# A change to a kernel

A Trainium2 kernel in raw Bass. Each change is traced through the code before it is run; then its result is given, and at the end why.

## The inputs

From the reference program:

~~~python
D_MODEL = 1024
BATCH = 1
SEQ = 512
DEPTH = 4
CHUNK = 64
QBLOCK = 128
ROPE_THETA = 10000.0
EPS = 1e-6
N_MIXERS = 3
N_A = (DEPTH + 2) // 3
N_B = (DEPTH + 1) // 3
N_C = DEPTH // 3
A_WIDTH = D_MODEL
CONV_WIDTH = 3
B_HEADS = 16
B_HEAD_DIM = 64
B_WIDTH = B_HEADS * B_HEAD_DIM
IDX_HEADS = 8
IDX_DIM = 64
IDX_ROPE_DIM = 32
TOPK_MAX = 256
B_IN_COLS = 4 * B_WIDTH + IDX_HEADS * IDX_DIM + IDX_DIM + IDX_HEADS
C_HEADS = 16
C_Q_LORA = 384
C_KV_LORA = 256
C_NOPE = 64
C_ROPE = 32
C_V = 64
C_QK = C_NOPE + C_ROPE
C_WIDTH = C_HEADS * C_V
C_IN_COLS = C_Q_LORA + C_KV_LORA + C_ROPE + C_WIDTH
DEPTH_2 = 1
CTX_LEN = 256
GRID_W = 64
NA_HEADS = 8
HEAD_DIM = 64
NA_WIDTH = NA_HEADS * HEAD_DIM
NA_WIN_ROWS = 8
NA_WIN_COLS = 16
GM_GROUPS = 8
GM_CHUNK = 128
GM_WIDTH = D_MODEL // 2
GM_GROUP_DIM = GM_WIDTH // GM_GROUPS
PEER_HEADS = 8
PEER_N_KEYS = 128
PEER_EXPERTS = PEER_N_KEYS * PEER_N_KEYS
PEER_TOPK = 16
PEER_QDIM = 256
PEER_HALF = PEER_QDIM // 2
PEER_BLOCK = 128
def setup_inputs(seed=0):
    out = dict(first_inputs(seed))
    for name, value in second_inputs(seed + 1).items():
        if name != "x":
            out[name + "_2"] = value
    return out
def setup_inputs(seed=0):
    import zlib
    import numpy as np
    out = dict(_drawn_inputs(seed))
    spreads = {}
    factors = {'a_conv_b': 2.838,
     'b_norm': 4.298,
     'b_q_norm': 8.0,
     'b_k_norm': 8.0,
     'c_norm': 8.0,
     'c_q_lat_norm': 8.0,
     'c_kv_lat_norm': 8.0,
     'c_q_norm': 8.0,
     'c_k_norm': 8.0,
     'ctx_2': 8.0,
     'c_ctx_2': 5.755,
     'ada_b_2': 4.896,
     'norm1_g_2': 28.963,
     'norm2_g_2': 200.0,
     'na_rpb_2': 200.0,
     'gm_ln_g_2': 200.0,
     'gm_bs_2': 64.0,
     'w_proj_a_2': 3.868,
     'final_g_2': 180.287,
     'peer_u_2': 2.773}
    for name, (base, spread) in spreads.items():
        noise = np.random.default_rng([zlib.crc32(name.encode()), seed]).standard_normal(out[name].shape)
        drawn = base * np.exp(spread * noise) if base else spread * noise
        out[name] = __import__('jax').numpy.asarray(drawn.astype(out[name].dtype))
    for name, factor in factors.items():
        out[name] = (out[name] * factor).astype(out[name].dtype)
    return out
~~~

## The kernel

This version passes the check below. Parts that the changes do not touch are left out, as marked.

~~~python
import concourse.bass as bass
from concourse import mybir
from contextlib import ExitStack
P = 128
D = 1024
S = 512
KT = D // P
NT = S // P
SLOT = 4096
NEG = -1.0e30
TAKEN = -3.0e38
EPS = 1e-6
# ... lines 13 to 26 left out
STREAM = [("a_in0", 8), ("a_out0", 2), ("b_idx", 2), ("b_in", 8), ("b_out", 2),
          ("c_lat", 2), ("c_uq", 4), ("c_uk", 2), ("c_z", 2), ("c_uv", 2), ("ada", 12), ("c_out", 2),
# ... lines 29 to 41 left out
CHUNK = {}
_n = 0
for _name, _k in CHUNKS:
    CHUNK[_name] = _n
    _n += _k
MEET_D = 3
LOADS = [(name, m) for name, k in STREAM[:[s[0] for s in STREAM].index("peer")] for m in range(k)]
def load_after(moved, place):
    LOADS.remove(moved)
    LOADS.insert(LOADS.index(place) + 1, moved)
# ... lines 52 to 58 stand in the diff
AT = {slot: n for n, slot in enumerate(LOADS)}
WORDS = {("b_idx", 1): 576, ("c_lat", 0): 3328, ("c_lat", 1): 2048}
WORDS.update({(name, m): 1024 for name in ("c_uk", "c_uv") for m in range(2)})
WORDS.update({("c_uq", m): 1152 for m in range(4)})
def ring_at(name, m):
    names = [s[0] for s in STREAM]
    i = names.index(name)
    while m >= STREAM[i][1]:
        m -= STREAM[i][1]
        i += 1
    return AT[names[i], m]
# ... lines 70 to 87 left out
for _name, _k in [("ident", 128), ("ones", 128), ("diag", 128), ("inv32", 32), ("inv16", 16), ("iota", 128),
# ... lines 89 to 94 left out
def build(nc, wstream, cols_d, const_d, rows_d, pos_d, x_d, ctx_d, rpb_d, ws_d, out_d):
# ... lines 96 to 104 left out
    with ExitStack() as ctx:
# ... lines 106 to 109 left out
        ring = sb("ring", [P, 2, SLOT])
# ... lines 111 to 121 left out
        ada = sb("ada", [P, 2, 48])
        small = sb("small", [P, 512])
        WORK = 32900
        def rounded(name, at, *shape):
            with ExitStack() as under:
                if at:
                    under.enter_context(nc.sbuf_tensor("under_" + name, [P, at], f32))
# ... lines 129 to 140 left out
        bank = ctx.enter_context(nc.psum_tensor("bank", [P, 8, 512], f32))
        def area(at, *shape):
            n = 1
            for k in shape:
                n *= k
            assert at + n <= WORK, (at, n)
            flat = work[:, at:at + n]
            if len(shape) == 1:
                return flat
            names = "abcd"[:len(shape)]
            return flat.rearrange("p (" + " ".join(names) + ") -> p " + " ".join(names),
                                  **{k: v for k, v in zip(names, shape)})
# ... lines 153 to 156 left out
        ident, ones, diag, eps = cst("ident"), cst("ones"), cst("diag"), cst("eps")
        slot_full = [sem("slot_full0"), sem("slot_full1")]
        slot_used = [sem("slot_used0"), sem("slot_used1")]
# ... lines 160 to 165 left out
        def signal(name):
            if name not in sems:
                sems[name] = sem(name)
            return sems[name]
# ... lines 170 to 190 left out
        def alone(eng):
            eng.sem_inc(passed, 1)
# ... lines 193 to 239 left out
        class Attention:
            def __init__(self, at, p_at, dim, group, ahead, q, k, v, z, bias, scale, tag):
                self.dim, self.group, self.ahead = dim, group, ahead
                self.rounded = {"b": b_out_rounded, "c": c_out_rounded}[tag]
                self.q, self.k, self.v, self.z, self.bias, self.scale, self.tag = q, k, v, z, bias, scale, tag
# ... lines 245 to 248 left out
                self.qF = area(at, 2, S)
                self.kF = area(at + 1024, 2, S)
                self.pT = area(at + 2048, 2, S)
# ... lines 252 to 260 left out
                h = n // NT
                if self.group == 1:
                    return x[0:self.dim, h % 2, :]
                return x[64 * (h % 2):64 * (h % 2) + 64, h // 2 % 2, :]
            def unit_at(self, n):
                w = (n + 6) // self.unit_steps
                return w if (n + 6) % self.unit_steps == 0 and w < self.units else None
        b_att = Attention(B_FREE, 16384, 64, 2, 3,
                          lambda t, w: B_QK[:, t, w * P:(w + 1) * P],
                          lambda t, w: B_QK[:, t, 1024 + w * P:1024 + (w + 1) * P],
                          lambda t, h: B_V[:, t, h * 64:(h + 1) * 64],
# ... lines 272 to 277 stand in the diff
                          lambda t, h: C_VT[:, t, h * 64:(h + 1) * 64],
                          C_Z, lambda qt, n: C_MASK[:, S - n:S], C_QK ** -0.5, "c")
        GV_TAKEN = 26
        D_QF = area(0, 4, S)
        D_KF = area(2048, 4, S + CTX)
        D_VR = area(5120, NT, S)
        D_MASK = area(7168, 3, 32)
        D_GU = area(8192, NT, S)
        D_GV = area(10240, NT, S)
        D_SGA = area(12288, KT, S)
# ... lines 288 to 302 left out
        silu_c = small[:, 480:496]
# ... lines 304 to 338 left out
        def _(sp):
# ... lines 340 to 343 left out
            for n, (name, m) in enumerate(LOADS):
                if n >= 2:
                    sp.wait_ge(slot_used[n % 2], n // 2)
                k = WORDS.get((name, m), SLOT)
                sp.dma_start(ring[:, n % 2, 0:k], wstream[FIRST[name] + m][:, 0:k]).then_inc(slot_full[n % 2], 16)
# ... lines 349 to 361 left out
            for s in range(2 * U_SLOTS):
                p, v = s % 2, s - U_SLOTS
                sp.wait_ge(slot_used[p], (peer + s) // 2)
                if v < 0:
                    sp.dma_start(ring[:, p, :], wstream[peer + 16 * (s // 8) + s % 8]).then_inc(slot_full[p], 16)
                else:
                    at = peer + 16 * (v // 8) + 8
                    sp.dma_start(ring[:, p, :].rearrange("p (k n) -> p k n", k=KT),
                                 wstream[at:at + KT].rearrange("k p n -> p k n")[:, :, v % 8 * 512:v % 8 * 512 + 512])\
                        .then_inc(slot_full[p], 16)
# ... lines 372 to 375 left out
            for p in range(2):
                sp.wait_ge(slot_full[p], (peer // 2 + U_SLOTS) * 16)
# ... lines 378 to 384 left out
        def _(pe):
            meet = Meeting(pe)
            pe.wait_ge(loaded, 80)
            def slot_view(p, k, n):
                return ring[:, p, 0:k * n].rearrange("q (k n) -> q k n", k=k)
            def begin_slot(p, turn):
                pe.wait_ge(slot_full[p], turn * 16 + 16)
            def modulation(m, b):
                n = AT["ada", m]
                begin_slot(n % 2, n // 2)
                pe.wait_ge(signal("silu_c"), 1)
                if m:
                    pe.wait_ge(signal("ada_taken"), m)
                sc = silu_c.rearrange("p (k s) -> p k s", s=2)
                w = slot_view(n % 2, KT, 512)
                for k in range(KT):
                    mm = pe.matmul(bank[0:2, b, :], sc[:, k, :], w[:, k, :], start=(k == 0), stop=(k == KT - 1))
                mm.then_inc(slot_used[n % 2], 1)
            def turn_modulation(m, b, row):
                pe.wait_ge(signal("ada_row"), m + 1)
                for j in range(4):
                    mm = pe.transpose(bank[:, b, 2 * j:2 * j + 2], row[:, j * P:(j + 1) * P], ident[0:2, 0:2])
                mm.then_inc(signal("ada_turned"), 1)
            def norm(tag):
                if tag in FILL:
                    pe.wait_ge(signal("residual_added"), KT * (NORMS.index(tag) - 1) + 6)
                    modulation(FILL[tag], 5)
                sq, done, turn = signal("norm_squared"), signal("norm_summed"), NORMS.index(tag)
                if tag in FUSED:
                    pe.wait_ge(signal("norm_added"), turn)
                    pe.matmul(bank[:, 0, :], ones, squares[:, 0, :], start=True, stop=True).then_inc(done, 1)
                else:
                    for k in range(KT):
                        pe.wait_ge(sq, KT * turn + k + 1)
                        mm = pe.matmul(bank[:, 0, :], ones, hF[:, k, :], start=(k == 0), stop=(k == KT - 1))
                    mm.then_inc(done, 1)
                if tag in FILL:
                    turn_modulation(FILL[tag], 5, FILL_ROW)
                    pe.wait_ge(signal("ada_taken"), FILL[tag] + 1)
# ... lines 424 to 533 left out
            def attention(a, modulated=()):
# ... lines 535 to 558 left out
                    for kt in range(n % NT + 1):
                        mm = pe.transpose(bank[:, 4 + n % 2, kt * P:(kt + 1) * P],
                                          a.p[:, n % NT, kt * P:(kt + 1) * P], ident)
                    mm.then_inc(p_turned, 1)
                def values(n):
                    h, qt = n // NT, n % NT
                    pe.wait_ge(p_moved, n + 1)
                    if qt == 0 and h >= 2:
                        pe.wait_ge(o_taken, h - 1)
                    for kt in range(qt + 1):
# ... lines 569 to 574 stand in the diff
                    if a.unit_at(n) is not None:
                        turn_qk(a.unit_at(n))
                    if n == -1:
                        for first_steps in range(a.ahead):
                            scores(first_steps)
                    if n >= 0:
# ... lines 581 to 590 stand in the diff
                pe.wait_ge(signal("lat_scaled"), 1)
                for k in range(5):
                    c0 = k * P if k < 3 else C_Q_LORA + C_ROPE + (k - 3) * P
                    if k == 4:
                        pe.wait_ge(signal("c_z_by_act"), 1)
                    for t in range(NT):
                        mm = pe.transpose(bank[:, (4 + k) % 8, t * P:(t + 1) * P], C_LAT[:, t, c0:c0 + P], ident)
                    mm.then_inc(turned, 1)
            def gate_chunk(c, b):
                w = chunk_parts(c, KT, P)
# ... lines 601 to 646 left out
            def norm_context():
                sq, done = signal("ctx_squared"), signal("ctx_summed")
                pe.wait_ge(signal("conv_convolved"), 16)
                for k in range(KT):
                    pe.wait_ge(sq, k + 1)
                    mm = pe.matmul(bank[:, 4, 0:CTX], ones, D_HC[:, k, :], start=(k == 0), stop=(k == KT - 1))
                mm.then_inc(done, 1)
            def project_many(name, groups, normed=None):
                ready, taken = signal(name + "_ready"), signal(name + "_taken")
                for g, (m, last, width, parts) in enumerate(groups):
# ... lines 657 to 662 left out
                    pairs = parts(ring[:, p, :])
# ... lines 664 to 667 left out
                    mm.then_inc(slot_used[p] if last else ready, 1)
# ... lines 669 to 824 left out
            def in_groups():
                out = []
                def add(m, parts, last):
# ... lines 828 to 830 left out
                for j in range(4):
                    add(0, one(512, lambda w, k, j=j: wk(w, k, j * P, P), lambda k: hF[:, k, :]), j == 3)
                for j in range(4):
                    add(1, one(512, lambda w, k, j=j: wk(w, k, j * P, P), lambda k: hF[:, k, :]), False)
                for j in range(4):
                    add(1, one(CTX, lambda w, k, j=j: wk(w, k, j * P, P), lambda k: D_HC[:, k, :]), j == 3)
                for m in (2, 3, 4):
                    for t in range(NT):
                        add(m, (512, lambda w, t=t: [(hF[:, k, t * P:(t + 1) * P], wk(w, k, 0, 512))
                                                     for k in range(KT)]), t == 3 and m > 2)
                    if m == 2:
                        for t in range(2):
                            add(m, (512, lambda w, t=t: [(D_HC[:, k, t * P:(t + 1) * P], wk(w, k, 0, 512))
                                                         for k in range(KT)]), t == 1)
                for m in (5, 6, 7, 8):
                    for j in range(4):
                        add(m, one(512, lambda w, k, j=j: wk(w, k, j * P, P), lambda k: hF[:, k, :]), j == 3)
# ... lines 848 to 855 left out
            def key_scores():
                p = AT["d_keys", 0] % 2
                begin_slot(p, AT["d_keys", 0] // 2)
                ready, taken = signal("ks_ready"), signal("ks_taken")
                for g in range(16):
# ... lines 861 to 863 left out
                    for j in range(4):
                        hp = 4 * hq + j
                        mm = pe.matmul(bank[:, g % 8, j * P:(j + 1) * P], R_Q[:, hp, t * P:(t + 1) * P],
                                       ring[:, p, hp * P:(hp + 1) * P], start=True, stop=True)
                    mm.then_inc(ready if g < 15 else slot_used[p], 1)
# ... lines 869 to 880 left out
            attention(b_att)
# ... lines 882 to 885 left out
            attention(c_att, ADA_BESIDE)
# ... lines 887 to 903 left out
        def _(act):
# ... lines 905 to 912 left out
            def norm(tag):
# ... lines 914 to 921 left out
                act.activation(rs[:, 0, :], bank[:, 0, :], ACT.Sqrt, scale=1.0 / D, bias=eps).then_inc(root, 1)
# ... lines 923 to 926 left out
                if tag in ("d1", "d2"):
                    c, before = (0, 0) if tag == "d1" else (24, KT)
                    for k in range(KT):
                        act.wait_ge(signal("norm_scaled"), before + k + 1)
                        act.activation(hF[:, k, :], hF[:, k, :], ACT.Identity, bias=ada[:, 0, c + k:c + k + 1])\
# ... lines 932 to 934 left out
            def round_tile(stage, k, out, x, ready, count):
                act.wait_ge(signal(ready), count)
                act.activation(out, x, ACT.Copy).then_inc(signal("rounded"), 1)
# ... lines 938 to 942 left out
            def conv_in(name):
# ... lines 944 to 946 left out
                def round_y(m):
                    act.wait_ge(done, before + m + 1)
                    act.activation(rest[:, m, :], work_y[:, m, :], ACT.Copy).then_inc(signal("rounded"), 1)
                def body(i):
                    for p in range(2):
# ... lines 952 to 955 left out
                        act.activation(conv_c[:, p, :], bank[:, 4 * p, :], ACT.Copy).then_inc(gate_c, 1)
# ... lines 957 to 964 left out
            def take_tokens(name, dst, widths, flip=0):
                ready, by_act = signal(name + "_ready"), signal(name + "_by_act")
                for m, width in enumerate(widths):
                    for t in (0, 1):
                        act.wait_ge(ready, 3 * m + t + 1)
                        act.activation(*shaped(dst(m, t), bank[:, 4 * ((half(name, m) + flip) % 2) + t, 0:width]),
                                       ACT.Copy).then_inc(by_act, 1)
            def take_alone(name, dst, widths, per, flip=0):
                ready, by_act = signal(name + "_ready"), signal(name + "_by_act")
                for m, width in enumerate(widths):
                    for t in range(NT):
# ... lines 976 to 979 left out
                        act.activation(*shaped(dst(m, t), bank[:, 4 * ((half(name, m) + flip) % 2) + t, 0:width]),
                                       ACT.Copy).then_inc(by_act, 1)
# ... lines 982 to 985 left out
            def take_b(i, dst, column):
                ready, by_act = signal("b_in_ready"), signal("b_in_by_act")
                for p in range(2):
                    for t in range(NT):
# ... lines 990 to 993 left out
                        act.activation(dst[:, t, ds(column + p * 512, 512)], bank[:, 4 * p + t, :], ACT.Copy)\
# ... lines 995 to 1003 left out
            def head_roots(before, sums, dim):
                act.wait_ge(signal("heads_summed"), before + 1)
                act.activation(sums, sums, ACT.Sqrt, scale=1.0 / dim, bias=eps).then_inc(signal("heads_root"), 1)
            def index_scores():
                turned, taken = signal("idx_turned"), signal("idx_turn_taken")
                scored, relued, added = signal("idx_scored"), signal("idx_relued"), signal("idx_added")
                for h in range(IDX_HEADS + 1):
                    act.wait_ge(turned, h + 1)
                    act.activation(idx_q[0:64, h, :] if h < IDX_HEADS else idx_k[0:64, :], bank[0:64, h % 2, :],
                                   ACT.Copy).then_inc(taken, 1)
                for n in range(3 * IDX_HEADS):
                    qt = 1 + n // IDX_HEADS
                    act.wait_ge(scored, n + 1)
                    if n >= 2:
# ... lines 1018 to 1024 stand in the diff
                width = a.dim * a.group
                def move_qk(w):
                    for i, (b, x) in enumerate(((2, a.qF), (3, a.kF))):
                        act.wait_ge(turned, 2 * w + i + 1)
                        act.activation(x[0:width, w % 2, :], bank[0:width, b, :], ACT.Copy).then_inc(moved, 1)
                def exps(n):
                    u, qt, size = n // NT % 2, n % NT, (n % NT + 1) * P
                    act.wait_ge(shifted, n + 1)
                    act.activation(a.p[:, qt, 0:size], a.p[:, qt, 0:size], ACT.Exp, scale=a.row_scale(n),
                                   bias=a.nm[:, u, qt:qt + 1],
                                   accum_out=a.sum[:, u, qt:qt + 1]).then_inc(weighed, 1)
                def move(n):
                    size = (n % NT + 1) * P
                    act.wait_ge(p_turned, n + 1)
                    if n >= 2:
                        act.wait_ge(summed, n - 1)
                    act.activation(a.pT[:, n % 2, 0:size], bank[:, 4 + n % 2, 0:size], ACT.Copy).then_inc(p_moved, 1)
                def round_o(k):
                    act.wait_ge(signal(a.tag + "_o_taken"), 2 * k + 2)
                    act.activation(a.rounded[:, k, :], hF[:, k, :], ACT.Copy).then_inc(signal("rounded"), 1)
                for n in range(-6, a.steps):
                    if n >= 0 and n + a.ahead - 1 < a.steps:
                        exps(n + a.ahead - 1)
                    if n >= 0:
                        move(n)
                    if a.unit_at(n) is not None:
                        move_qk(a.unit_at(n))
                    if n == -1:
                        for first_steps in range(a.ahead - 1):
# ... lines 1054 to 1059 stand in the diff
                act.wait_ge(signal("c_lat_by_act"), 4)
                act.wait_ge(signal("c_lat_by_dve"), 4)
                for t in range(NT):
                    act.activation(area(C_FREE, C_Q_LORA), C_LAT[:, t, 0:C_Q_LORA], ACT.Square,
                                   accum_out=lat_st[:, 0, t:t + 1])
                    ins = act.activation(area(C_FREE + 512, C_KV_LORA), C_LAT[:, t, 416:672], ACT.Square,
                                         accum_out=lat_st[:, 1, t:t + 1])
                    order(ins)
                act.activation(lat_st[:, 0, :], lat_st[:, 0, :], ACT.Sqrt, scale=1.0 / C_Q_LORA, bias=eps)
                act.activation(lat_st[:, 1, :], lat_st[:, 1, :], ACT.Sqrt, scale=1.0 / C_KV_LORA, bias=eps)\
                    .then_inc(squared, 1)
            def round_latents():
                for k in range(5):
                    act.wait_ge(signal("lat_turned"), k + 1)
                    gain = col("q_lat", k) if k < 3 else col("kv_lat", k - 3)
                    act.activation(lat_rounded[:, k, :], bank[:, (4 + k) % 8, :], ACT.Copy, scale=gain)\
                        .then_inc(signal("rounded"), 1)
            def norm_context():
# ... lines 1078 to 1082 left out
                act.activation(rs[:, 0, 0:CTX], bank[:, 4, 0:CTX], ACT.Sqrt, scale=1.0 / D, bias=eps).then_inc(root, 1)
            def spread():
# ... lines 1085 to 1088 left out
                act.activation(ln_st[:, 2, 0:4], ln_st[:, 1, 0:4], ACT.Sqrt, scale=1.0 / 512, bias=eps)\
                    .then_inc(signal("vn_root"), 1)
            def take_many(name, takes):
                ready, taken = signal(name + "_ready"), signal(name + "_taken")
                made = 0
                for g, (m, last, dst, func) in enumerate(takes):
                    n = ring_at(name, m)
                    if last:
                        act.wait_ge(slot_used[n % 2], n // 2 + 1)
# ... lines 1098 to 1108 left out
            def in_takes():
                out = [(0, j == 3, D_QF[:, j, :].rearrange("p (t r c) -> p t r c", t=NT, r=8), ACT.Copy)
                       for j in range(4)]
                out += [(1, False, D_KF[:, j, 0:S], ACT.Copy) for j in range(4)]
                out += [(1, j == 3, D_KF[:, j, S:S + CTX], ACT.Copy) for j in range(4)]
                out += [(2, False, D_VR[:, t, :], ACT.Copy) for t in range(NT)]
                out += [(2, t == 1, D_V[:, 8 + t, :], ACT.Copy) for t in range(2)]
# ... lines 1116 to 1120 left out
            def neighbourhood():
                weighed, turned, moved = signal("n_weighed"), signal("n_p_turned"), signal("n_p_moved")
                shifted, summed = signal("n_shifted"), signal("n_summed")
                def exps(n):
# ... lines 1125 to 1127 left out
                    act.activation(D_P[:, n % 3, :], D_P[:, n % 3, :], ACT.Exp, scale=0.125,
                                   bias=st[:, 2, qt:qt + 1], accum_out=st[:, 3, qt:qt + 1]).then_inc(weighed, 1)
                def move(n):
# ... lines 1131 to 1133 left out
                    act.activation(D_PT[:, n % 3, :], bank[:, 3 + n % 3, :], ACT.Copy).then_inc(moved, 1)
# ... lines 1135 to 1142 left out
            def split_hi(turn, p):
                act.wait_ge(slot_full[p], FIRST["peer"] // 2 * 16 + turn * 16 + 16)
                if not first(turn):
                    act.wait_ge(signal(f"split_used{p}"), turn)
                act.activation(SPLIT[:, p, 0, :], ring[:, p, :], ACT.Copy).then_inc(signal("split_hi"), 1)
            def key_scores():
                ready, taken = signal("ks_ready"), signal("ks_taken")
                n = AT["d_keys", 0]
                for g in range(16):
# ... lines 1152 to 1154 left out
                    else:
                        act.wait_ge(slot_used[n % 2], n // 2 + 1)
                    act.activation(R_S[:, t, 4 * hq:4 * hq + 4, :].rearrange("p a k -> p (a k)"),
                                   bank[:, g % 8, :], ACT.Copy).then_inc(taken, 1)
                    if g == 11:
                        split_hi(0, 0)
            def hidden_units():
# ... lines 1162 to 1164 left out
                def keep_gates(i, p, j):
# ... lines 1166 to 1168 left out
                    for x in range(2):
                        g = 2 * j + x
                        act.wait_ge(gated, 8 * chunk + g + 1)
                        act.activation(G_STAGE[:, p, :, 4 * g:4 * g + 4],
                                       bank[:, 4 + g % 4, :].rearrange("p (t r) -> p r t", t=4), ACT.Copy).then_inc(kept, 1)
# ... lines 1174 to 1205 left out
                for c in range(3):
                    act.wait_ge(signal("choice_turned"), c + 1)
                    act.activation(E_T[:, c, :], bank[:, 4 + c, :], ACT.Copy).then_inc(signal("choice_moved"), 1)
# ... lines 1209 to 1214 left out
            def outputs():
                used, w_made, w_hi = [signal("split_used0"), signal("split_used1")], signal("w_made"), signal("w_hi_made")
                def weights(i, p):
                    if not first(i):
                        act.wait_ge(used[p], U_SLOTS // 2 + i)
                    for j in range(ROWS_S):
                        act.wait_ge(w_made, 8 * i + 4 * p + j + 1)
                        act.activation(W[:, 4 * p + j, 0, :], hF[:, 4 * p + j, :], ACT.Copy).then_inc(w_hi, 1)
# ... lines 1223 to 1231 left out
            act.activation(silu_c, col("c", 0, 16), ACT.Silu).then_inc(signal("silu_c"), 1)
# ... lines 1233 to 1248 left out
            attention(b_att)
# ... lines 1250 to 1255 left out
            take_tokens("c_uk", uk_dst, [512] * 2, 1)
            act.wait_ge(signal("c_uk_by_act"), 4)
            act.wait_ge(signal("c_uk_by_dve"), 4)
            act.wait_ge(signal("kr_spread"), 1)
            square_heads(lambda t: C_QKT[:, t, 16:32, :].rearrange("p h d -> p (h d)"), head_sq_c[0:1], 2)
            head_roots(2, small[:, 64:128], C_QK)
            take_alone("c_uq", uq_dst, [384] * 4, 2, 1)
            act.wait_ge(signal("c_uq_by_act"), 16)
            square_heads(lambda t: C_QKT[:, t, 0:16, :].rearrange("p h d -> p (h d)"), head_sq_c, 3)
            take_gate("c_z", "c_z1", C_Z, [(4 + j, 4 + j) for j in range(4)])
# ... lines 1266 to 1272 stand in the diff
            conv_in("a_in1")
            norm_context()
            norm("d1")
            take_many("d_q", in_takes())
            meet()
            neighbourhood()
            meet()
            norm("d2")
            take_many("d_wq", [(m, j == 3, R_Q[:, 4 * m + j, :], ACT.Copy) for m in range(4) for j in range(4)])
            key_scores()
# ... lines 1283 to 1286 left out
        def _(dve):
# ... lines 1288 to 1291 left out
            def tables():
# ... lines 1293 to 1295 left out
                for n, at, c0 in ((32, "inv32", 0), (16, "inv16", 2)):
                    ang, turns, tmp = (area(2048 * j + 1024 * (n == 16), NT, n) for j in range(3))
                    for t in range(NT):
                        order(v.tensor_scalar(ang[:, t, :], cst(at), posf[:, t:t + 1], None, ALU.mult))
                    order(v.tensor_scalar(turns, ang, float(1 / (2 * 3.141592653589793)), None, ALU.mult))
                    order(v.tensor_scalar(turns, turns, magic, None, ALU.add))
# ... lines 1302 to 1309 left out
                    v.tensor_scalar(trig[:, c0, :, 0:n], tmp, -1.0, 1.5707963267948966, ALU.mult, ALU.add)\
# ... lines 1311 to 1314 left out
            def norm(tag, gain, ready=None):
                if tag in FILL:
                    take_row(FILL[tag], 5, FILL_ROW)
                    take_modulation(FILL[tag], 5)
                if tag == "d2":
                    order(v.scalar_tensor_tensor(out=A2, in0=ada[:, 0, 32:40], scalar=1.0,
                                                 in1=col("norm2", 0, 8), op0=ALU.add, op1=ALU.mult))
# ... lines 1322 to 1336 left out
            def conv_in(name, j):
# ... lines 1338 to 1346 left out
                def body(i):
                    for p in range(2):
# ... lines 1349 to 1356 left out
                        order(v.tensor_scalar(y, u[:, 2:514], tap[2], cols[:, ds(b0 + m, 1)], ALU.mult, ALU.add))
                        order(v.scalar_tensor_tensor(out=y, in0=u[:, 1:513], scalar=tap[1], in1=y,
                                                     op0=ALU.mult, op1=ALU.add))
                        order(v.scalar_tensor_tensor(out=y, in0=u[:, 0:512], scalar=tap[0], in1=y,
                                                     op0=ALU.mult, op1=ALU.add))
# ... lines 1362 to 1369 left out
            def add_square(tag, k):
                dve.wait_ge(signal("norm_squared"), KT * NORMS.index(tag) + k + 1)
                if k:
                    ins = v.tensor_tensor(squares[:, 0, :], squares[:, 0, :], squares[:, k, :], ALU.add)
# ... lines 1374 to 1377 left out
            def add_residual(name, tag):
                for m in range(2):
                    p = half(name, m)
                    for j in range(4):
                        k = 4 * m + j
                        dve.wait_ge(signal("parts_used"), CHUNK[name] + k + 1)
                        v.tensor_tensor(xF[:, k, :], xF[:, k, :], bank[:, 4 * p + j, :], ALU.add)\
# ... lines 1385 to 1398 left out
            def rope(x, half, c, *tmp):
# ... lines 1400 to 1410 left out
                order(v.tensor_tensor(x2, t[2], t[3], ALU.add))
# ... lines 1412 to 1418 left out
            def head_sums(sq, before, at):
                squared, reduced = signal("heads_squared"), signal("heads_reduced")
                for t in range(NT):
                    dve.wait_ge(squared, NT * before + t + 1)
                    v.reduce_sum(small[:, at + 16 * t:at + 16 * t + 16],
                                 sq(t).rearrange("p (h d) -> p h d", h=16), AX).then_inc(reduced, 1)
                dve.wait_ge(reduced, NT * before + NT)
                dve.sem_inc(signal("heads_summed"), 1)
            def head_roots(before, at, scale=None):
                dve.wait_ge(signal("heads_root"), before + 1)
                order(v.reciprocal(small[:, 128 + at:192 + at], small[:, at:at + 64]))
                if scale is not None:
                    order(v.tensor_scalar(small[:, 128 + at:192 + at], small[:, 128 + at:192 + at], scale, None, ALU.mult))
            def times_roots(x, at, dim, gain=None):
                for t in range(NT):
                    r = small[:, 128 + at + 16 * t:128 + at + 16 * t + 16]
                    order(v.tensor_tensor(x(t), x(t), r.rearrange("p (h a) -> p h a", a=1)
                                          .broadcast_to([P, 16, dim]), ALU.mult))
            def index_scores():
                relued, added = signal("idx_relued"), signal("idx_added")
                for n in range(3 * IDX_HEADS):
# ... lines 1440 to 1445 left out
                    else:
                        ins = v.scalar_tensor_tensor(out=idx_score[:, qt - 1, 0:w], in0=idx_rel[:, n % 2, 0:w],
                                                     scalar=wi, in1=idx_score[:, qt - 1, 0:w],
                                                     op0=ALU.mult, op1=ALU.add)
                    ins.then_inc(added, 1)
                    dve.wait_ge(added, n + 1)
                for qt in range(1, NT):
                    s = idx_score[:, qt - 1, qt * P:(qt + 1) * P]
                    ins = v.tensor_tensor(s, s, diag, ALU.add)
# ... lines 1455 to 1469 left out
            def attention(a, modulated=()):
# ... lines 1471 to 1473 left out
                def bias(n):
# ... lines 1475 to 1478 left out
                    v.tensor_tensor_reduce(out=a.p[:, qt, 0:size], in0=bank[:, a.score_banks[n % a.ahead], 0:size],
                                           in1=a.bias(qt, size), scale=1.0, scalar=-3.0e38, op0=ALU.add,
# ... lines 1481 to 1484 left out
                def scale(n):
# ... lines 1486 to 1494 left out
                        .then_inc(o_taken, 1)
                def rest_o(k):
                    take_rest(a.tag + "_out", k, rest[:, k, :], hF[:, k, :], a.rounded[:, k, :])
                for first_steps in range(a.ahead):
                    bias(first_steps)
                    if first_steps:
                        scale(first_steps - 1)
                for n in range(a.steps):
                    h = n // NT
                    if n % NT == 1 and h >= 1:
# ... lines 1505 to 1518 stand in the diff
                dve.wait_ge(signal("lat_sq"), 1)
                order(v.reciprocal(lat_st, lat_st))
                for t in range(NT):
                    for j, (a, b) in enumerate(((0, 384), (416, 672))):
                        ins = v.tensor_scalar(C_LAT[:, t, a:b], C_LAT[:, t, a:b], lat_st[:, j, t:t + 1], None, ALU.mult)
                order(ins)
                dve.sem_inc(signal("lat_scaled"), 1)
                for t in range(NT):
                    ins = v.tensor_copy(C_QKT[:, t, 16:32, C_NOPE:C_QK],
                                        C_LAT[:, t, C_Q_LORA:C_Q_LORA + C_ROPE].rearrange("p (a d) -> p a d", a=1)
# ... lines 1529 to 1536 left out
            def take_row(m, b, row):
                n = AT["ada", m]
                dve.wait_ge(slot_used[n % 2], n // 2 + 1)
                v.tensor_copy(row, bank[0:2, b, :]).then_inc(signal("ada_row"), 1)
            def take_modulation(m, b):
                b0 = COLS["ada_b"][0]
                dve.wait_ge(signal("ada_turned"), m + 1)
                v.tensor_tensor(ada[:, :, ds(4 * m, 4)], bank[:, b, 0:8].rearrange("p (j s) -> p s j", s=2),
                                cols[:, ds(b0 + 4 * m, 4)].rearrange("p (a j) -> p a j", a=1)
                                .broadcast_to([P, 2, 4]), ALU.add).then_inc(signal("ada_taken"), 1)
            def modulated_gains():
                for s in range(2):
                    order(v.scalar_tensor_tensor(out=A1[:, s, :], in0=ada[:, s, 8:16], scalar=1.0,
                                                 in1=col("norm1", 0, 8), op0=ALU.add, op1=ALU.mult))
            def norm_context():
# ... lines 1552 to 1557 left out
                for k in range(KT):
                    v.tensor_scalar(D_HC[:, k, :], D_HC[:, k, :], ada[:, 1, k:k + 1], None, ALU.add)
            def spatial():
# ... lines 1561 to 1565 left out
                for t in range(NT):
                    ins = v.tensor_scalar(D_GV[:, t, :], D_GV[:, t, :], ln_st[:, 0, t:t + 1], None, ALU.add)
# ... lines 1568 to 1575 left out
                for g in range(GROUPS):
                    dve.wait_ge(signal("gm_mixed"), g + 1)
                    u = D_GU[:, :, g * 64:(g + 1) * 64]
                    v.scalar_tensor_tensor(out=u, in0=bank[:, g, 0:256].rearrange("p (n d) -> p n d", n=NT),
                                           scalar=col("gm_bs", g), in1=u, op0=ALU.add, op1=ALU.mult)
                meet()
            def neighbourhood():
# ... lines 1583 to 1585 left out
                def scale(n):
# ... lines 1587 to 1597 left out
                def bias(n):
# ... lines 1599 to 1605 left out
                    order(v.tensor_tensor_reduce(out=D_P[:, n % 3, :], in0=bank[:, n % 3, :],
                                                 in1=D_BIAS[:, h % 2, BIAS_OF[qt], :], scale=1.0,
                                                 scalar=-3.0e38, op0=ALU.add, op1=ALU.max,
# ... lines 1609 to 1617 left out
                for n in range(last):
                    scale(n)
# ... lines 1620 to 1625 left out
            def merge():
                ready = signal("d_pa_ready")
                taken = signal("d_pa_taken")
                for m, gate_ in ((0, D_SGA), (1, D_SGB)):
                    n_slot = AT[("d_pa", "d_pb")[m], 0]
                    for n in range(8):
                        if n < 7:
                            dve.wait_ge(ready, 7 * m + n + 1)
                        else:
                            dve.wait_ge(slot_used[n_slot % 2], n_slot // 2 + 1)
                        v.tensor_tensor(gate_[:, n, :], gate_[:, n, :], bank[:, n, :], ALU.mult).then_inc(taken, 1)
                dve.wait_ge(taken, 16)
                v.tensor_tensor(D_M, D_SGA, D_SGB, ALU.add)
                meet()
            def add_gated():
                ready = signal("d_out_ready")
                for g in range(8):
                    n = AT["d_out", g // 4]
                    if g % 4 < 3:
                        dve.wait_ge(ready, 3 * (g // 4) + g % 4 + 1)
                    else:
                        dve.wait_ge(slot_used[n % 2], n // 2 + 1)
                    v.scalar_tensor_tensor(out=xF[:, g, :], in0=bank[:, g, :], scalar=ada[:, 0, 16 + g:17 + g],
                                           in1=xF[:, g, :], op0=ALU.mult, op1=ALU.add)\
# ... lines 1650 to 1666 left out
            def routing():
# ... lines 1668 to 1671 left out
                for t in range(NT):
# ... lines 1673 to 1679 left out
                    ins = v.tensor_tensor(R_CAND[:, :, 0:16], sv[:, :, 0, 0:1].broadcast_to([P, 8, 16]),
                                          sv[:, :, 1, :], ALU.add)
                    for h in range(PEER_HEADS):
                        ins = v.tensor_tensor(
                            R_CAND[:, h, 16:136].rearrange("p (i j) -> p i j", i=15),
                            sv[:, h, 0, 1:16].rearrange("p (i a) -> p i a", a=1).broadcast_to([P, 15, 8]),
                            sv[:, h, 1, 0:8].rearrange("p (a j) -> p a j", a=1).broadcast_to([P, 15, 8]), ALU.add)
# ... lines 1687 to 1694 left out
                    order(v.tensor_tensor(R_RF[:, 1, :], R_RF[:, 1, :], R_COL8, ALU.add))
# ... lines 1696 to 1739 left out
            def outputs():
# ... lines 1741 to 1758 left out
                for k in range(KT):
                    dve.wait_ge(signal("v_summed"), k + 1)
                    v.scalar_tensor_tensor(out=xF[:, k, :], in0=bank[:, k, :], scalar=ada[:, 0, 40 + k:41 + k],
                                           in1=xF[:, k, :], op0=ALU.mult, op1=ALU.add).then_inc(signal("v_added"), 1)
# ... lines 1763 to 1779 left out
            dve.sem_inc(signal("idx_rotated"), 1)
            index_scores()
            selection()
            for part in range(2):
# ... lines 1784 to 1789 left out
                if part == 1:
                    head_roots(0, 0, b_att.scale)
# ... lines 1792 to 1794 left out
            attention(b_att)
# ... lines 1796 to 1806 left out
            for part in (1, 0):
# ... lines 1808 to 1811 left out
                head_roots(3 - part, 64 * part, None if part else c_att.scale)
# ... lines 1813 to 1821 left out
            attention(c_att, ADA_BESIDE)
# ... lines 1823 to 1840 left out
        def _(pool):
# ... lines 1842 to 1852 left out
            def neighbourhood_operands():
# ... lines 1854 to 1877 left out
                for h in range(NA_HEADS):
                    if h == 1:
                        pool.wait_ge(stage_over, 3 * MEET_D)
                    pool.wait_ge(rpb_in, 3 * 16 * (h + 1))
                    for v in range(3):
                        b = D_BIAS[:, h % 2, v, 0:256].rearrange("p (k c) -> p k c", c=32)
                        ins = g.tensor_tensor(b, b, D_MASK[:, v, :].rearrange("p (a c) -> p a c", a=1)
                                              .broadcast_to([P, 8, 32]), ALU.add)
                    order(ins)
                    g.tensor_scalar(D_BIAS[:, h % 2, :, 0:256], D_BIAS[:, h % 2, :, 0:256], 8.0, None, ALU.mult)\
                        .then_inc(bias_made, 1)
                    if h + 1 < NA_HEADS:
# ... lines 1890 to 1895 stand in the diff
                    order(g.tensor_copy(H_SPLIT[:, k, 0, :], hF[:, k, :]))
                    g.tensor_tensor(H_SPLIT[:, k, 1, :], hF[:, k, :], H_SPLIT[:, k, 0, :], ALU.subtract)\
                        .then_inc(signal("h_split"), 1)
            def split_lo():
                hi, lo = signal("split_hi"), signal("split_lo")
                with pool.Fori(0, U_SLOTS) as i:
                    for p in range(2):
                        pool.wait_ge(hi, 2 * i + p + 1)
                        nc.gpsimd.tensor_tensor(SPLIT[:, p, 1, :], ring[:, p, :], SPLIT[:, p, 0, :],
                                                ALU.subtract).then_inc(lo, 1)
                        pool.wait_ge(lo, 2 * i + p + 1)
                        pool.sem_inc(slot_used[p], 1)
            def weight_parts(name, slots, k_tiles, width, tokens=0, m0=0, c0=0, chunk=None):
                made, hi, used = signal("parts_made"), signal("parts_hi"), signal("parts_used")
                g, c = nc.gpsimd, CHUNK[chunk or name] + c0
                for m in range(m0, m0 + slots):
                    n = ring_at(name, m)
                    w = ring[:, n % 2, 0:k_tiles * width].rearrange("q (k n) -> q k n", k=k_tiles)
# ... lines 1914 to 1917 left out
                    pool.wait_ge(slot_full[n % 2], n // 2 * 16 + 16)
# ... lines 1919 to 1927 left out
                    pool.sem_inc(slot_used[n % 2], 1)
            weight_parts("a_in0", 8, KT, 512)
            weight_parts("a_out0", 2, KT, 512)
            weight_parts("b_idx", 1, KT, 512, 2)
            weight_parts("b_idx", 1, KT, 72, 4, 1, 4)
            weight_parts("b_in", 2, KT, 512)
            weight_parts("b_in", 6, KT, 512, 2, 2, 8)
            arrange_bias()
            weight_parts("b_out", 2, KT, 512)
            weight_parts("c_lat", 1, KT, 416, 2)
            weight_parts("c_lat", 1, KT, 256, 4, 1, 4)
            weight_parts("c_z", 1, KT, 512, 0, 0, 0, "c_z0")
            weight_parts("c_uk", 2, 2, 512, 2)
# ... lines 1941 to 1946 stand in the diff
            neighbourhood_operands()
            pool.wait_ge(signal("normed"), KT * 6)
            split_input()
            split_lo()
def _slots(w, chunk=512):
    import numpy as np
    k, n = w.shape
    out = []
    for c in range(0, n, chunk):
        part = w[:, c:c + chunk]
# ... lines 1957 to 1959 left out
def _layout(inputs):
# ... lines 1961 to 2014 left out
    at = np.arange(P)
# ... lines 2016 to 2020 left out
    const = {"ident": np.eye(P), "ones": np.ones((P, P)),
             "diag": np.where((at[:, None] < 64) & (at[None] >= 64), NEG, 0.0),
             "inv32": np.tile(inv[0], (P, 1)), "inv16": np.tile(inv[1], (P, 1)),
             "iota": np.tile(at, (P, 1)), "colmask": np.concatenate([colmask, colmask]), "eps": np.full((P, 1), EPS)}
# ... lines 2025 to 2030 left out
    where = 128 + (j[None, :, None] - (at // 64)[:, None, None]) * 31 + c[None, None, :] - (at % 64)[:, None, None] + 15
# ... lines 2032 to 2052 left out
~~~

## The check

Each version is built for the chip and then run in the instruction-level simulator with its race detector on. The run must end, and the outputs must be finite and agree with the reference within bounds. A version can fail by a data race, a semaphore race, a deadlock, NaN or inf, wrong values, a read of memory that it has not written, or a refusal by the build. The simulator fills memory that was never written with NaN and refuses most reads of bytes that still belong to an earlier tile.

## Change 1, to the kernel above

~~~diff
--- before.py
+++ after.py
@@ -52,7 +52,10 @@
 FILL = {"b": 0, "c": 1, "a1": 9, "d1": 10, "d2": 11}
 for _m, _place in ((0, ("a_out0", 1)), (1, ("b_out", 1)), (9, ("c_out", 1)), (10, ("a_out1", 1)), (11, ("d_out", 1))):
     load_after(("ada", _m), _place)
-ADA_BESIDE = range(2, 9)
+ADA_BESIDE = range(2, 4)
+ADA_SPREAD = range(4, 9)
+def spread_from(m):
+    return 8 + 8 * (m - 4)
 load_after(("c_z", 0), ("c_lat", 1))
 load_after(("c_uk", 0), ("c_z", 0))
 load_after(("c_uk", 1), ("c_uk", 0))
@@ -272,6 +275,7 @@
                           B_Z, lambda qt, n: B_BIAS[:, qt, 0:n], 64 ** -0.5, "b")
         C_MASK = area(2048, S)
         C_ROW = area(2560, S)[0:2, :]
+        C_SUM = area(3072, 2, S)
         FILL_ROW = area(24192, S)[0:2, :]
         c_att = Attention(C_FREE, 0, 96, 1, 2,
                           lambda t, w: C_QKT[:, t, w, :], lambda t, w: C_QKT[:, t, 16 + w, :],
@@ -569,6 +573,13 @@
                         mm = pe.matmul(bank[a.rows_of(h), 7, qt * P:(qt + 1) * P], a.v(kt, h),
                                        a.pT[:, n % 2, kt * P:(kt + 1) * P], start=(kt == 0), stop=(kt == qt))
                     mm.then_inc(summed, 1)
+                def add_partitions(m):
+                    pe.wait_ge(signal("ada_taken"), m)
+                    pe.wait_ge(signal("ada_added"), m - ADA_SPREAD[0] + 1)
+                    for j in range(4):
+                        mm = pe.matmul(bank[:, 6, 2 * j:2 * j + 2], C_SUM[:, m % 2, j * P:(j + 1) * P], ones[:, 0:2],
+                                       start=True, stop=True)
+                    mm.then_inc(signal("ada_turned"), 1)
                 for n in range(-6, a.steps):
                     if n >= 0 and n + a.ahead < a.steps:
                         scores(n + a.ahead)
@@ -581,10 +592,12 @@
                         turn(n)
                     if n >= 1:
                         values(n - 1)
-                    if n >= 0 and n % NT == 0 and n // NT - 1 in modulated:
-                        turn_modulation(n // NT - 1, 6, C_ROW)
-                    if n >= 0 and n % NT == 2 and n // NT in modulated:
-                        modulation(n // NT, 6)
+                    if n >= 0 and n % NT == 0 and n // NT + 1 in modulated:
+                        turn_modulation(n // NT + 1, 6, C_ROW)
+                    if n >= 0 and n % NT == 2 and n // NT + 2 in modulated:
+                        modulation(n // NT + 2, 6)
+                    if modulated and n - 14 in [spread_from(m) for m in ADA_SPREAD]:
+                        add_partitions(ADA_SPREAD[(n - 22) // 8])
                 values(a.steps - 1)
             def latents():
                 turned = signal("lat_turned")
@@ -1018,7 +1031,13 @@
                         act.wait_ge(added, n - 1)
                     act.activation(idx_rel[:, n % 2, 0:(qt + 1) * P], bank[:, 2 + n % 4, 0:(qt + 1) * P],
                                    ACT.Relu).then_inc(relued, 1)
-            def attention(a):
+            def scale_row_tile(m, k):
+                at = AT["ada", m]
+                if k == 0:
+                    act.wait_ge(slot_full[at % 2], at // 2 * 16 + 16)
+                w = ring[:, at % 2, k * 512:(k + 1) * 512]
+                act.activation(w, w, ACT.Copy, scale=silu_c[:, 2 * k:2 * k + 1]).then_inc(signal("ada_scaled"), 1)
+            def attention(a, modulated=()):
                 turned, moved = signal(a.tag + "_qk_turned"), signal(a.tag + "_qk_moved")
                 weighed, p_turned, p_moved = (signal(a.tag + x) for x in ("_weighed", "_p_turned", "_p_moved"))
                 shifted, summed = signal(a.tag + "_shifted"), signal(a.tag + "_pv_summed")
@@ -1054,6 +1073,8 @@
                             exps(first_steps)
                     if n >= 2 * NT and n % (2 * NT) == 3:
                         round_o(n // (2 * NT) - 1)
+                    if modulated and spread_from(ADA_SPREAD[0]) <= n < spread_from(ADA_SPREAD[-1] + 1):
+                        scale_row_tile(ADA_SPREAD[n // 8 - 1], n % 8)
                 round_o(KT - 1)
             def latents():
                 squared = signal("lat_sq")
@@ -1266,7 +1287,7 @@
             head_roots(3, small[:, 0:64], C_QK)
             take_alone("c_uv", uv_dst, [512] * 2, 1)
             meet()
-            attention(c_att)
+            attention(c_att, ADA_BESIDE)
             act.dma_start(D_CTX, ctx_d).then_inc(signal("ctx_and_ws_in"), 16)
             act.dma_start(D_WS, ws_d).then_inc(signal("ctx_and_ws_in"), 16)
             norm("a1")
@@ -1505,14 +1526,16 @@
                         finish(h - 1)
                     if n % NT == 1 and h % 2 and h >= 3:
                         rest_o((h - 3) // 2)
-                    if n % NT == 3 and h in modulated:
-                        take_row(h, 6, C_ROW)
+                    if n % NT == 3 and h + 2 in modulated:
+                        take_row(h + 2, 6, C_ROW)
                     if n + a.ahead < a.steps:
                         bias(n + a.ahead)
                     if n + a.ahead - 1 < a.steps:
                         scale(n + a.ahead - 1)
-                    if n % NT == 0 and h - 1 in modulated:
-                        take_modulation(h - 1, 6)
+                    if n % NT == 0 and h + 1 in modulated:
+                        take_modulation(h + 1, 6)
+                    if modulated and n - 14 in [spread_from(m) for m in ADA_SPREAD]:
+                        take_modulation(ADA_SPREAD[(n - 22) // 8], 6)
                 finish(15)
                 rest_o(KT - 1)
             def latents():
@@ -1890,6 +1913,19 @@
                         if h >= 1:
                             pool.wait_ge(shifted, NT * h)
                         load_bias(h + 1)
+            def modulation():
+                g = nc.gpsimd
+                for m in ADA_SPREAD:
+                    at, i = AT["ada", m], m - ADA_SPREAD[0]
+                    w = ring[:, at % 2, :].rearrange("q (k n) -> q k n", k=KT)
+                    pool.wait_ge(signal("ada_scaled"), KT * i + KT)
+                    if i >= 2:
+                        pool.wait_ge(signal("ada_turned"), m - 1)
+                    order(g.tensor_tensor(w[:, 0:4, :], w[:, 0:4, :], w[:, 4:8, :], ALU.add))
+                    order(g.tensor_tensor(w[:, 0:2, :], w[:, 0:2, :], w[:, 2:4, :], ALU.add))
+                    g.tensor_tensor(C_SUM[:, m % 2, :], w[:, 0, :], w[:, 1, :], ALU.add).then_inc(signal("ada_added"), 1)
+                    pool.wait_ge(signal("ada_added"), i + 1)
+                    pool.sem_inc(slot_used[at % 2], 1)
             def split_input():
                 g = nc.gpsimd
                 for k in range(KT):
@@ -1941,6 +1977,7 @@
             weight_parts("c_uq", 4, 3, 384, 2)
             weight_parts("c_z", 1, KT, 512, 0, 1, 0, "c_z1")
             weight_parts("c_uv", 2, 2, 512, 2)
+            modulation()
             weight_parts("c_out", 2, KT, 512)
             weight_parts("a_in1", 8, KT, 512)
             weight_parts("a_out1", 2, KT, 512)
~~~

### Trace

Step 1. Hunks in order.
- Constants: `ADA_BESIDE` shrinks from 2..8 to 2..3; `ADA_SPREAD` is 4..8; `spread_from(m)` gives 8, 16, 24, 32, 40.
- `C_SUM = area(3072, 2, S)`: floats 3072..4095 of the work area.
- PE `add_partitions`: waits `ada_taken` and `ada_added`, writes bank 6 columns 0..7, increments `ada_turned`.
- PE main loop: chunk offsets become +1 and +2; `add_partitions` is called.
- ACT `scale_row_tile`: waits `slot_full`, scales the ring in place, increments `ada_scaled`. `attention` gains `modulated`.
- ACT main loop calls it for 8 <= n < 48; the call site passes `ADA_BESIDE`.
- DVE loop: `take_row` and `take_modulation` shift offsets; the spread chunks call only `take_modulation`.
- Pool `modulation()`: folds the ring into `C_SUM`, increments `ada_added` and `slot_used`; it is called after `c_uv`.

Step 2. The PE-only chunks, 2 and 3. `modulation(n // NT + 2, 6)` runs at n = 2 (m = 2) and n = 6 (m = 3). DVE `take_row(h + 2, 6, C_ROW)` runs at n = 3 and n = 7. PE `turn_modulation(n // NT + 1, 6, C_ROW)` runs at n = 4 (h = 1, m = 2) and n = 8 (m = 3). DVE `take_modulation(h + 1, 6)` runs at the same n. For m = 2, `modulation` waits `ada_taken` >= 2, which the fills for tags "b" (m = 0) and "c" (m = 1) supply. The row wait is `ada_row` >= 3, and `take_row` has then run for 0, 1 and 2. For m = 3 it is 4 after four calls. These counts agree.

Step 3. Spread indices. ACT at n = 8 has `ADA_SPREAD[8 // 8 - 1]` = 4 with k = 0; at n = 15, m = 4 with k = 7; at n = 24, m = 6 with k = 0; at n = 47, m = 8 with k = 7. PE and DVE test `n - 14` in {8, 16, 24, 32, 40}, so n = 22, 30, 38, 46, 54, and `(n - 22) // 8` is 0..4. Steps run to 63 (16 units of 4), so every chunk is covered once.

Step 4. Can the spread loops wait on each other in a ring? Pool for m = 4 waits `ada_scaled` >= 8, met by ACT after n = 15. Pool then makes `ada_added` 1 and releases the slot. PE at n = 22 waits `ada_taken` >= 4 (chunks 0..3 taken, the last at DVE n = 8) and `ada_added` >= 1. It makes `ada_turned` 5, and DVE waits for m + 1 = 5. For m = 6, pool waits `ada_turned` >= 5, meaning chunk 4 was read out of the same `C_SUM` half. For m = 8, pool waits 7, which PE gives at n = 38, before ACT needs anything from that release. ACT at n = 24 needs slot 6 loaded; that load needs slot 4 released by pool, which depends on ACT n = 15 only. No cycle within attention.

Step 5. Is the ring protected? ACT writes in place after `slot_full`, one `ada_scaled` increment per tile. Pool waits for all eight tiles and orders its two in-place adds with `order`. It raises `slot_used` only after waiting `ada_added` >= i + 1, so the sync engine's reload follows both engines' accesses. One increment per slot, as the matmul gave before; the `n // 2` counts hold. ACT rewriting the ring does not disturb PE, since chunks 4..8 no longer go through `modulation` on PE.

Step 6. Is the arithmetic right? Scaling partition rows of tile k by `silu_c[:, 2 * k:2 * k + 1]`, summing the eight tiles, then `matmul(..., C_SUM[...], ones[:, 0:2])` sums over partitions and leaves the 128 outputs on partitions: the transposed row. Column 0 of `silu_c` per k is stream 0, so both columns receive stream 0. Readers of stream 1 are `modulated_gains` (columns 8..15, chunks 2 and 3) and `norm_context` (`ada[:, 1, k]`, chunks 0 and 1). Printed reads of columns 16..35, chunks 4..8, use index 0. This also explains why 2 and 3 stayed on PE.

Step 7. Operand rules. Pool touches only SBUF (ring and `C_SUM`), so its ban on PSUM is respected. Each `add_partitions` matmul writes two columns with its own `start=True`; the Trainium skill's PSUM page says such a start clears written-bits over the bank rather than data, and nothing accumulates afterwards, so the four pairs survive. `C_SUM` is written by pool before PE reads, through `ada_added`. Whether 3072..4095 is free during this attention depends on `C_FREE` and other areas in left-out lines; not decided here.

Step 8. Bank 6 reuse. PE at n = 22 waits `ada_taken` >= 4, so DVE has read chunk 3 out of bank 6; at n = 30 it waits 5, so chunk 4 was taken. For the spread chunks DVE reads only after `ada_turned`. Guarded both ways.

Step 9. Waits belonging to what was removed. For chunks 4..8 the old route was `modulation`, `take_row`, `turn_modulation`, `take_modulation`. Signals kept: `slot_used` (pool), `ada_turned` (PE), `ada_taken` (DVE). The remaining one is `ada_row`, incremented in `take_row`: `v.tensor_copy(row, bank[0:2, b, :]).then_inc(signal("ada_row"), 1)`. Who replaces it for 4..8? `add_partitions` increments `ada_turned` only; `scale_row_tile` `ada_scaled` only; pool's `modulation` `ada_added`, `slot_used` and, through `order`, Pool's own semaphore only. No added line increments `ada_row`.

Step 10. Does anything later wait on its absolute count? `FILL = {..., "a1": 9, "d1": 10, "d2": 11}` is unchanged. PE's `norm("a1")` calls `modulation(9, 5)`, which waits `ada_taken` >= 9: chunks 0..8 all taken, so it passes and its matmul releases the slot. DVE's `norm("a1")` calls `take_row(9, 5, FILL_ROW)`, raising `ada_row` from 4 to 5, then `take_modulation(9, 5)`, which waits `ada_turned` >= 10. That value stands at 9. PE then runs `turn_modulation(9, 5, FILL_ROW)`, whose first line is `pe.wait_ge(signal("ada_row"), m + 1)`, that is 10. The count is 5.

Step 11. Could another increment arrive? DVE's next `take_row` is for m = 10, in the later norm "d1", behind the wait for `ada_turned` >= 10 that only PE's stuck `turn_modulation(9)` would satisfy. Even if both later rows came, the total would be 7. A left-out increment is excluded by the count: before the change twelve `take_row` calls matched m + 1 exactly for each chunk, and the diff adds none. PE and DVE wait for each other for ever.

Step 12. Weighing. The missing `ada_row` counts stop PE in `norm("a1")` on every schedule. The occupancy of `C_SUM` is the only earlier open point, and nothing printed shows a clash there. The increments of `ada_scaled`, `ada_added` and `ada_turned` in the new code are each single-engine and in order, and the values look right. The forecast is a hang just after the second attention, with PE waiting for `ada_row` 10 at a count of 5 and DVE waiting for `ada_turned` 10 at 9.

Verdict before the run: it deadlocks (chance of passing: 3 in 100).

### Result

The version deadlocked.

~~~text
DeadlockException: Deadlock detected!
simulate(): machine quiescent with 41 timeline(s) still parked — deadlock:
  core 0 I-10487: parked on SemWait { wait: SyncWait { sync_type: semaphore, id: 180, ant_name: Some("normed"), wait_mode: sem_ge_imm, wait_value: Some(25), wait_reg: None }, receive_overhead_ns: 8 }
  core 0 I-13838: parked on SemWait { wait: SyncWait { sync_type: semaphore, id: 132, ant_name: Some("ada_turned"), wait_mode: sem_ge_imm, wait_value: Some(10), wait_reg: None }, receive_overhead_ns: 7 }
[cut]
~~~

## Trying a fix

Steps 9 to 11 found this fault. The message's `ada_turned` wait for 10 is DVE's `take_modulation(9, 5)`; PE withholds it at `ada_row` 10, count 5. The message is cut before any `ada_row` line. The repair makes PE's wait count only chunks with rows.

~~~diff
--- before.py
+++ after.py
@@ -406,5 +406,5 @@
                 mm.then_inc(slot_used[n % 2], 1)
             def turn_modulation(m, b, row):
-                pe.wait_ge(signal("ada_row"), m + 1)
+                pe.wait_ge(signal("ada_row"), m + 1 - (len(ADA_SPREAD) if m > ADA_SPREAD[-1] else 0))
                 for j in range(4):
                     mm = pe.transpose(bank[:, b, 2 * j:2 * j + 2], row[:, j * P:(j + 1) * P], ident[0:2, 0:2])
~~~

Chunks 0 to 3 still wait for 1 to 4; chunks 9, 10 and 11 wait for 5, 6 and 7, exactly the `take_row` calls made by then. No increment is added, and those of `ada_row` all come from DVE's `take_row`, in order, so no new semaphore race comes with the patch. The remaining risk lies in what the hang hid: whether `C_SUM` at floats 3072 to 4095 is free, and whether the spread chunks' values, and their orders against later accesses, are right. Both look likely. Chance of passing: 85 in 100.

The patched version passed the check.

The pass confirms that the missing `ada_row` counts were the only fault the check finds in this version, and that the values and the use of `C_SUM` satisfy it; the patched version was not run on a chip. The patch cures the fault: each later wait asks for exactly the rows made by then. It adds no order and gives up no part of the change. `turn_modulation` is the only printed wait on `ada_row`.

## Why change 1 failed

The deciding rule is that a wait for an absolute count needs that many increments, whoever makes them; it comes from the code. Before the change, `take_row` ran once for each of chunks 0 to 11, so `m + 1` was exact at every wait. A chip would hang as well, because the unsatisfiable wait is in the program; not run.

The trace in hindsight. The forecast was right. Step 9 decided it by asking who replaces the `ada_row` increment, and steps 10 and 11 carried it to the two waits that block each other.

Step 7 left the occupancy of `C_SUM` open because of left-out lines; the patched version, which does not move `C_SUM`, settles that for the check only. Step 11's claim that no unseen line raises `ada_row` was an inference from the twelve matching calls; the hang and the pass with lowered counts support it. The trace named no second fault, and the run of the patched version showed none.

To carry over. When some items of a sequence move to a new route, list every semaphore the old route raised per item, and recount each later wait whose value comes from the item's index, including waits in unchanged helper functions.
